# A change to a kernel

A Trainium2 kernel in Tile for eight cores. Each change is traced through the code before it is run; then its result is given, and at the end why.

## The inputs

From the reference program:

~~~python
D_MODEL = 1024
BATCH = 1
SEQ = 512
DEPTH = 2
GRID_W = 64
CTX_LEN = 256
NA_HEADS = 8
NA_HEAD_DIM = 64
NA_WIN_H = 8
NA_WIN_W = 16
DN_HEADS = 4
DN_HEAD_DIM = 128
DN_CONV = 5
DN_CHUNK = 64
FN_GROUPS = 4
FN_GROUP_DIM = 128
N_BRANCH = 3
MLP_HIDDEN = 4 * D_MODEL
ROPE_BASE = 10000.0
EPS = 1e-6
NA_W = NA_HEADS * NA_HEAD_DIM
DN_W = DN_HEADS * DN_HEAD_DIM
FN_W = FN_GROUPS * FN_GROUP_DIM
CTX_SIDE_W = 2 * NA_W + 2 * DN_W + 4 * DN_HEADS
IN_W = CTX_SIDE_W + NA_W + 2 * DN_W + FN_W + N_BRANCH * D_MODEL
SIDE_SIZES = (NA_W, NA_W, DN_W, DN_W, 2 * DN_HEADS, 2 * DN_HEADS)
REST_SIZES = (NA_W, DN_W, DN_W, FN_W, N_BRANCH * D_MODEL)
kernel_name = 'hybrid_na_deltanet_fnet_diffusion_block'
_drawn_inputs = setup_float32
def setup_float32(seed: int = 0) -> dict:
    key = jax.random.key(0)
    ks = jax.random.split(key, 24)
    f32 = jnp.float32
    d = D_MODEL
    nrm = lambda k, shape, s: jax.random.normal(k, shape, f32) * s
    a_init = jax.random.uniform(ks[0], (DEPTH, 2, DN_HEADS), f32, 1.0, 16.0)
    dt = jnp.exp(jax.random.uniform(ks[1], (DEPTH, 2, DN_HEADS), f32, math.log(1e-3), math.log(1e-1)))
    return {
        'x': nrm(ks[2], (BATCH, SEQ, d), 1.0),
        'c': nrm(ks[3], (BATCH, d), 1.0),
        'ctx': nrm(ks[4], (BATCH, CTX_LEN, d), 1.0),
        'c_ctx': nrm(ks[5], (d,), 1.0),
        'w_ada': nrm(ks[6], (DEPTH, d, 6 * d), 0.5 * d ** -0.5),
        'b_ada': nrm(ks[7], (DEPTH, 6 * d), 0.02),
        'norm1': 1.0 + nrm(ks[8], (DEPTH, d), 0.02),
        'w_in': nrm(ks[9], (DEPTH, d, IN_W), d ** -0.5),
        'conv_w': nrm(ks[10], (DEPTH, DN_CONV, 3 * DN_W), DN_CONV ** -0.5),
        'a_log': jnp.log(a_init),
        'dt_bias': dt + jnp.log(-jnp.expm1(-dt)),
        'dn_norm': 1.0 + nrm(ks[11], (DEPTH, DN_HEAD_DIM), 0.02),
        'rpb': nrm(ks[12], (DEPTH, NA_HEADS, 2 * NA_WIN_H - 1, 2 * NA_WIN_W - 1), 0.1),
        'w_na_o': nrm(ks[13], (DEPTH, NA_W, d), NA_W ** -0.5),
        'w_dn_o': nrm(ks[14], (DEPTH, DN_W, d), DN_W ** -0.5),
        'w_fn': nrm(ks[15], (DEPTH, FN_W, d), FN_W ** -0.5),
        'w_out': nrm(ks[16], (DEPTH, d, d), d ** -0.5),
        'norm2': 1.0 + nrm(ks[17], (DEPTH, d), 0.02),
        'w_mlp1': nrm(ks[18], (DEPTH, d, MLP_HIDDEN), d ** -0.5),
        'w_mlp2': nrm(ks[19], (DEPTH, MLP_HIDDEN, d), MLP_HIDDEN ** -0.5),
        'norm_f': 1.0 + nrm(ks[20], (d,), 0.02),
    }
def setup_float32(seed=0):
    import zlib
    import numpy as np
    out = dict(_drawn_inputs(seed))
    spreads = {}
    factors = {'norm1': 8.0, 'dn_norm': 8.0, 'rpb': 28.601, 'norm2': 4.918, 'norm_f': 8.287}
    for name, (base, spread) in spreads.items():
        noise = np.random.default_rng([zlib.crc32(name.encode()), seed]).standard_normal(out[name].shape)
        drawn = base * np.exp(spread * noise) if base else spread * noise
        out[name] = __import__('jax').numpy.asarray(drawn.astype(out[name].dtype))
    for name, factor in factors.items():
        out[name] = (out[name] * factor).astype(out[name].dtype)
    return out
def setup_inputs():
    return {k: jnp.asarray(v).astype(jnp.bfloat16) for k, v in setup_float32(0).items()}
~~~

## The kernel

This version passes the check below. Parts that the changes do not touch are left out, as marked.

~~~python
import numpy as np
import ml_dtypes
from contextlib import ExitStack
import concourse.bass as bass
import concourse.tile as tile
from concourse import mybir
from concourse.kernels.custom_comms.mesh import tile_mesh_reducescatter_device, tile_mesh_alltoall_device
F32 = mybir.dt.float32
I32 = mybir.dt.int32
BF = mybir.dt.bfloat16
FH = mybir.dt.float16
AF = mybir.ActivationFunctionType
ALU = mybir.AluOpType
AX = mybir.AxisListType.X
W8 = ("core_a", "core_b", "hbm")
G8 = [list(range(8))]
LAT, CTX, T = 512, 256, 768
NEG = -1.0e30
LVL = [1, 2, 4, 8, 16, 32, 64]
NF = [4, 5, 0, 1, 2, 3]
NB = [5, 4, 3, 2, 1, 0]
bfn = ml_dtypes.bfloat16
def _dbg(nc, name, ap):
    pass
def input_shard_spec():
    return {
        "x": (None, W8, None),
        "ctx": (None, W8, None),
        "a_log": (None, "hbm", ("core_a", "core_b")),
        "dt_bias": (None, "hbm", ("core_a", "core_b")),
        "rpb": (None, W8, None, None),
        "w_na_o": (None, None, W8),
        "w_fn": (None, None, W8),
        "w_mlp1": (None, None, W8),
        "w_mlp2": (None, W8, None),
    }
def _consts():
    P = np.arange(128)
# ... lines 39 to 46 left out
    lm = np.zeros((2, 128, 7, 128), np.float32)
    for n, s in enumerate(LVL):
        f = ((i // s) % 2 == 1) & ((j // s) == (i // s) - 1)
        lm[0, :, n] = f
# ... lines 51 to 61 left out
    def tdft(n):
        tt = np.arange(n)
        b = 2 * np.pi * (np.outer(tt, tt) % n) / n
        m = np.stack([np.cos(b), -np.sin(b)], 1) / np.sqrt(n)
        h = n // 2
        out = [m[:, :, q * h:(q + 1) * h].reshape(n // 128, 128, 2, h).transpose(1, 0, 2, 3) for q in range(2)]
        return np.concatenate(out, 0)
# ... lines 69 to 74 left out
    c["wmask"] = np.tile(np.stack(wm, 1), (8, 1, 1))
# ... lines 76 to 80 left out
def kernel(tc, ins, outs):
# ... lines 82 to 93 left out
    C = _consts()
    def inl(name, dt=FH):
        npdt = {FH: np.float16, BF: bfn, F32: np.float32}[dt]
        return nc.inline_tensor(np.ascontiguousarray(C[name]).astype(npdt), name="cst_%s_%s" % (name, dt))
    st = ExitStack()
    with st:
# ... lines 100 to 107 left out
        drp = st.enter_context(tc.tile_pool(name="drp", bufs=1, space=bass.MemoryType.DRAM))
        def PM(dt=F32, n=512):
            return pm.tile([128, n], dt, tag="pm", name="pm")
        def PF(dt=F32, n=512):
            return pf.tile([128, n], dt, tag="pf", name="pf")
        def PG(dt=F32, n=512):
            return pg.tile([128, n], dt, tag="pg", name="pg")
        def ct(name, shape, dt=FH, pool=cp, tag=None):
            return pool.tile(shape, dt, name=name, tag=tag or name)
        dma = nc.sync.dma_start
        V, S_, G_, PE = nc.vector, nc.scalar, nc.gpsimd, nc.tensor
# ... lines 119 to 124 left out
        W = [dict() for _ in range(2)]
        def ada_src(l):
            return ins["w_ada"][l].rearrange("(k p) n -> p k n", p=128)
        big = []
        def load_ada(l, c):
            if l == 0 and c == 1:
                big.append(wp.tile([128, 4, 8, 256], BF, name="wadab", tag="wout"))
            if l == 0 and c == 0:
                t = ap.tile([128, 8, 256], BF, name="wada", tag="yg")
            elif l == 1 and c == 2:
                t = wp.tile([128, 8, 256], BF, name="wadac", tag="w1")
            else:
                t = big[0][:, c - 1 if l == 0 else c + 2]
            if c or l:
                hold(t[:, 0, 0:1])
            off = pid * 256 if c == 0 else 2048 + pid * 512 + 256 * (c - 1)
            dma(out=t[:, :, :], in_=ada_src(l)[:, :, bass.ds(off, 256)])
            wada.append(t)
        WI = {"k": ("wA", 0, 128), "q": ("wA", 128, 128), "v": ("wA", 256, 128), "vab": ("wA", 384, 80),
              "na": ("wB", 0, 128), "fn": ("wB", 128, 128), "z": ("wB", 256, 128),
              "g2": ("wC", 0, 128), "g0": ("wC", 128, 128), "g1": ("wC", 256, 128)}
        WSZ = {"wA": 464, "wB": 384, "wC": 384}
        WCOL = {"vab": ((448, None, 16), (384, 512 + pid * 64, 64)), "k": ((0, 1024 + hd, 128),), "q": ((128, 2576 + hd, 128),),
# ... lines 148 to 150 left out
        def load_win(l, key):
            w = W[l]
            tn = WI[key][0]
            if tn not in w:
                w[tn] = wp.tile([128, 8, WSZ[tn]], BF, name="%s_%d" % (tn, l), tag=tn)
            wi = ins["w_in"][l].rearrange("(k p) n -> p k n", p=128)
            for dst, off, n in WCOL[key]:
                dma(out=w[tn][:, :, dst:dst + n], in_=wi[:, :, 2048:2064] if off is None else wi[:, :, bass.ds(off, n)])
        def load_mrg(l, hd_=False):
            w = W[l]
            t = w["wna"] = wp.tile([64, 8, 128], BF, name="wna%d" % l, tag="wna")
            if hd_:
                V.tensor_scalar(out=t[:, 0, 0:1], in0=mark["ap"][0:64], scalar1=0.0, scalar2=None, op0=ALU.mult)
            dma(out=t[:], in_=ins["w_na_o"][l].rearrange("(k p) n -> p k n", p=64))
            t = w["wfn"] = wp.tile([128, 4, 128], BF, name="wfn%d" % l, tag="wfn")
            if hd_:
                hold(t[:, 0, 0:1])
            dma(out=t[:], in_=ins["w_fn"][l].rearrange("(k p) n -> p k n", p=128))
        def load_dn(l):
            t = W[l]["wdn"] = wp.tile([128, 4, 1024], BF, name="wdn%d" % l, tag="wA")
            for c in range(2):
                hold(t[:, 2 * c, 0:1])
                dma(out=t[:, 2 * c:2 * c + 2, :], in_=ins["w_dn_o"][l].rearrange("(k p) n -> p k n", p=128)[:, 2 * c:2 * c + 2, :])
        def load_wide(l, name, src, kk, n, c):
            w = W[l]
            if name not in w:
                w[name] = wp.tile([128, kk, n], BF, name="%s_%d" % (name, l), tag=name)
            h = kk // 4
            dma(out=w[name][:, c * h:(c + 1) * h, :], in_=ins[src][l].rearrange("(k p) n -> p k n", p=128)[:, c * h:(c + 1) * h, :])
        mark = {}
        def hold(dst):
            G_.tensor_scalar(out=dst, in0=mark["ap"], scalar1=0.0, scalar2=None, op0=ALU.mult)
# ... lines 183 to 208 left out
        def cj(name, shape, dt=FH):
            t = ct(name, shape, dt)
            src = inl(name, dt)
            dma(out=t[:], in_=src[(bass.ds(jj * 128, 128),) + tuple(slice(None) for _ in shape[1:])])
            return t
# ... lines 214 to 226 left out
        def cj2(t, name):
            nd = len(t.shape)
            dma(out=t[:], in_=inl(name)[(bass.ds(jj * 128, 128),) + tuple(slice(None) for _ in range(nd - 1))])
        def load_bias(l):
            base = drp.tile([15, 64], BF, name="rb%d" % l)
            dma(out=base[:, :], in_=zero[0:15, 0:64])
            dma(out=base[:, 16:47], in_=ins["rpb"][l, 0])
            rp = drp.tile([8, 16 * 960 + 48], BF, name="rp%d" % l)
            dma(out=rp[:, 0:16 * 960].rearrange("r (y e) -> r y e", y=16), in_=base[:, :].rearrange("a b -> (a b)").unsqueeze(0).unsqueeze(0).to_broadcast([8, 16, 960]))
            br = ct("br%d" % l, [128, 8, 48], BF, tag="br")
            src = rp[:, :]
            skew = bass.AP(src.tensor, src.offset + 7 * 64 + 15, [[960 - 1, 128], [64, 8], [1, 48]])
            dma(out=br[:], in_=skew)
            bt = ct("bt%d" % l, [128, 3, 8, 32], BF, tag="bt")
            for i, u0 in enumerate((16, 8, 0)):
                G_.tensor_tensor(out=bt[:, i], in0=br[:, :, u0:u0 + 32], in1=wmask[:, i, :].unsqueeze(1).to_broadcast([128, 8, 32]), op=ALU.add)
            bias.append(bt)
        def loads(l):
            if l == 0:
                hold(rope[:, 0, 0, 0:1])
                cj2(rope, "rope")
                hold(lmask[:, 0, 0:1])
                cj2(lmask, "lmask")
                hold(wmask[:, 0, 0:1])
                dma(out=wmask[:], in_=inl("wmask", BF)[:, :, :])
                hold(zero[:, 0:1])
                load_bias(0)
                W[0]["wC"] = wp.tile([128, 8, 384], BF, name="wC_0", tag="wC")
                for key in ("g2", "g0", "g1"):
                    hold(W[0]["wC"][:, 0, WI[key][1]:WI[key][1] + 1])
                    load_win(0, key)
                hold(W[0]["wB"][:, 0, 128:129])
                load_win(0, "fn")
                hold(dftc[:, 0:1])
                dma(out=dftc[:], in_=inl("dftc")[:, :])
                hold(dftl[:, 0, 0, 0:1])
                cj2(dftl, "dftl")
                hold(dftx[:, 0, 0, 0:1])
                cj2(dftx, "dftx")
                hold(W[0]["wB"][:, 0, 256:257])
                load_win(0, "z")
                load_ada(0, 1)
                load_ada(0, 2)
                for c in range(3):
                    load_ada(1, c)
                yield
            yield
            if l == 1:
                for key in ("fn", "z", "g0", "g2", "g1"):
                    tn, c0 = WI[key][:2]
                    hold(W[1][tn][:, 0, c0:c0 + 1])
                    load_win(1, key)
                    yield
            load_mrg(l, True)
            load_dn(l)
            yield
            for nm in ("w2", "wout", "w1"):
                while nm != "w2" and "G01" not in mods1:
                    yield
                if nm == "wout" and l == 0:
                    make_dg(1, G_)
                src, kk, n = {"wout": ("w_out", 8, 1024), "w1": ("w_mlp1", 8, 512), "w2": ("w_mlp2", 4, 1024)}[nm]
                W[l][nm] = wp.tile([128, kk, n], BF, name="%s_%d" % (nm, l), tag=nm)
                for c in range(4):
                    hold(W[l][nm][:, c * (kk // 4), 0:1])
                    load_wide(l, nm, src, kk, n, c)
                    if nm == "wout" or c % 2:
                        yield
        ones = ct("ones", [128, 128], BF)
# ... lines 296 to 304 left out
        def rsqrt(out, in_, eps):
            pp, n = out.shape
            t = sp.tile([128, 8], F32, name="rsq", tag="rsq")[0:pp, 0:n]
            V.tensor_scalar(out=t, in0=in_, scalar1=eps, scalar2=None, op0=ALU.add)
            G_.tensor_tensor(out=out, in0=t, in1=mhalf[0:pp, 0:n], op=ALU.pow)
        def allgather(dst, src, pat="R p f -> S p R f"):
            with tc.collective(replica_groups=G8, shared_outs=[dst], sems=1) as cc:
                (rv,) = cc.sems
                inc = cc.remote_dma_broadcast_einops(dst, src, remote_sem=rv, repeat=pat)
                cc.wait_inc(rv, inc, acquire=[dst])
        def open_coll(outs_, n):
            return tc.collective(replica_groups=G8, shared_outs=outs_, sems=n)
        def send(cc, i, dst, src, a2a=False):
            kw = {"rearrange": "R p S f -> S p R f"} if a2a else {"repeat": "R p f -> S p R f"}
            inc = cc.remote_dma_broadcast_einops(dst, src, remote_sem=cc.sems[i], **kw)
            cc.wait_inc(cc.sems[i], inc, acquire=[dst])
# ... lines 321 to 342 left out
        def cond(parts, tx=None):
# ... lines 344 to 360 left out
            else:
                g = tx[0]
                send(*tx[1:], g[:], m[:].rearrange("p j v -> p (j v)"))
            o = 0
            for l, part in parts:
                nj = (2, 4)[part]
                def pick(chunk, v):
                    view = g[:, :, 2 * o:2 * (o + nj)].rearrange("p r (j v) -> p r j v", v=2)
                    return view[:, chunk // nj:(chunk + 8) // nj, :, v]
                def r8(a):
                    return a.rearrange("p (r j) -> p r j", j=nj)
                def AB(q, b, a, nrm):
                    A = ct("A%d%d" % (q, l), [128, 2, 8], F32)
                    B = ct("B%d%d" % (q, l), [128, 2, 8], F32)
                    for v in range(2):
                        V.scalar_tensor_tensor(out=r8(A[:, v, :]), in0=pick(a, v), scalar=1.0, in1=r8(nrm[:, l, :]), op0=ALU.add, op1=ALU.mult)
                        V.tensor_copy(r8(B[:, v, :]), pick(b, v))
                    mods[l]["AB%d" % q] = (A, B)
# ... lines 379 to 389 left out
        def make_dg(l, E):
            t = ct("dg%d" % l, [128, 3, 5, 128], tag="dg")
            if l:
                hold(t[:, 0, 0, 0:1])
            E.tensor_tensor(out=t[:], in0=identh[:].unsqueeze(1).unsqueeze(1).to_broadcast([128, 3, 5, 128]),
                            in1=cw[:, :, l, :].unsqueeze(3).to_broadcast([128, 3, 5, 128]), op=ALU.mult)
            dgs.append(t)
# ... lines 397 to 422 left out
        xsq = sp.tile([96, 1024], BF, name="xsq", tag="ytm")
        ss0 = sp.tile([96, 1], F32, name="ss0", tag="s1")
        S_.activation(xsq[:], xin[:], AF.Square, accum_out=ss0[:])
        PC = [(0, 32, 0), (32, 64, 0), (64, 96, 1)]
        def spread(p, n):
            s1 = sp.tile([96, 1], F32, name="s1", tag="s1")[0:n]
            rsqrt(s1, p, 1024 * 1e-6)
            dg1 = sp.tile([96, 96], F32, name="dg1", tag="dg1", bufs=1)[0:n, 0:n]
            V.tensor_scalar(out=dg1, in0=identf[0:n, 0:n], scalar1=s1, scalar2=32.0, op0=ALU.mult, op1=ALU.mult)
            p = PM()
            PE.matmul(p[:, 0:n], lhsT=onesf[0:n, :], rhs=dg1, start=True, stop=True)
            return p[:, 0:n]
        def norm_stats(a, b, key):
            n = b - a
            sq = sp.tile([128, 8, 96], BF, name="sqx", tag="sqx", bufs=1)[:, :, 0:n]
            S_.activation(sq, xo[:, :, a:b], AF.Square)
            p = PM()
            for k in range(8):
                PE.matmul(p[0:n, 0:1], lhsT=sq[:, k, :], rhs=ones[:, 0:1], start=(k == 0), stop=(k == 7))
            return spread(p[0:n, 0:1], n)
        def h_piece(l, q, pc, hT, r, cc, i, E=None):
            A, B = mods[l]["AB%d" % q]
            a, b, v = PC[pc]
            xa = sp.tile([128, 8, 32], F32, name="xa", tag="xa")
            (E or G_).tensor_tensor(out=xa[:], in0=xo[:, :, a:b], in1=A[:, v, :].unsqueeze(2).to_broadcast([128, 8, 32]), op=ALU.mult)
            ho = sp.tile([128, 8, 32], FH, name="ho", tag="ho", bufs=3)
            t = sp.tile([128, 8, 32], F32, name="nt", tag="nt")
            V.tensor_tensor(out=t[:], in0=xa[:], in1=r.unsqueeze(1).to_broadcast([128, 8, 32]), op=ALU.mult)
            V.tensor_tensor(out=ho[:], in0=t[:], in1=B[:, v, :].unsqueeze(2).to_broadcast([128, 8, 32]), op=ALU.add)
            send(cc, i, hT[:, pc].rearrange("p r k t -> p r (k t)"), ho[:].rearrange("p k t -> p (k t)"))
        def new_h(tag):
            return ap.tile([128, 3, 8, 8, 32], FH, name=tag, tag=tag)
        ALLS = [(0, 512), (512, 256)]
        LATS = [(0, 512)]
        def hseg(hT, k, t0):
            return hT[:, 0:2, :, k, :].rearrange("p a r t -> p r a t") if t0 == 0 else hT[:, 2, :, k, :]
        def hsub(hT, k, t0, n):
            if t0 < 512:
                return hT[:, 0:2, t0 // 64:(t0 + n) // 64, k, :].rearrange("p a r t -> p r a t")
            return hT[:, 2, (t0 - 512) // 32:(t0 - 512 + n) // 32, k, :]
        def proj(hT, w, key, segs, P):
            tn, c0, m = WI[key]
            for t0, n in segs:
                p = P()
                for k in range(8):
                    PE.matmul(p[0:m, 0:n], lhsT=w[tn][:, k, c0:c0 + m], rhs=hsub(hT, k, t0, n), start=(k == 0), stop=(k == 7))
                yield p, t0, n
        def f3(a):
            return a.rearrange("p (m i) -> p m i", i=128)
        def layer(l, hT):
            w = W[l]
            last = l == 1
            segs = LATS if last else ALLS
            TT = 512 if last else T
            nch = TT // 128
            q0 = 2 if last else 0
            R = {}
            def dn():
                vT = ap.tile([64, T], FH, name="vT", tag="vT")
                abT = ap.tile([16, T], F32, name="abT", tag="sc3")
                cin, sil = {}, {}
                for key in ("k", "q", "v"):
                    t = cin[key] = ap.tile([128, 776], FH, name="cin" + key, tag="cin" + key)
# ... lines 486 to 489 left out
                def pj(key, seg, PM=PM):
                    if last and key == "q" and seg[0]:
                        return
                    for p, t0, n in proj(hT, w, key, [seg], PM):
                        if key == "vab":
                            V.tensor_copy(abT[:, t0:t0 + n], p[64:80, 0:n])
                            S_.copy(vT[:, t0:t0 + n], p[0:64, 0:n])
                        else:
                            o = 2 if t0 == 0 else 518
                            (V.tensor_copy if key != "k" else S_.copy)(cin[key][:, o:o + n], p[:, 0:n])
                dg = dgs[l]
                def conv(key, seg, PM=PM):
                    t0, n = seg
                    if t0 == 0:
                        sil[key] = ap.tile([128, T], FH, name="sil" + key, tag="sil" + key)
                    elif last and key == "q":
                        return
                    t = sil[key]
# ... lines 508 to 511 left out
                    tt = sp.tile([128, 512], FH, name="tnh", tag="ytm")
# ... lines 513 to 516 left out
                def st6(nm, shape=(6,)):
                    return sp.tile([128] + list(shape), F32, name=nm, tag=nm)
                chk = [jT * 128 + 512, nT * 128 + 512, jT * 384, jT * 128 + 128, nT * 128 + 128, nT * 384]
                def tok(key, PM=PM):
                    t = qk[key] = ap.tile([128, 6, 128], FH, name="tm" + key, tag="cin" + key)
                    for gi in range(2):
                        s0 = max(gi * 3, q0 if key == "q" else 0)
                        s1 = gi * 3 + 3
                        p = PM()
                        for s in range(s0, s1):
                            m = s - s0
                            PE.matmul(p[:, m * 128:(m + 1) * 128], lhsT=sil[key][:, bass.ds(chk[s], 128)], rhs=identh[:], start=True, stop=True)
                        S_.copy(t[:, s0:s1, :], f3(p[:, 0:(s1 - s0) * 128]))
                        mark["ap"] = t[:, s0, 0:1]
                hv = lambda a: a.rearrange("p n (a f) -> p (n a) f", f=64)
                def rot(key, E):
                    t1 = ap.tile([128, 4, 128], FH, name="rt1" + key, tag={"k": "kT", "q": "silk"}[key])
                    t2 = ap.tile([128, 4, 128], FH, name="rt2" + key, tag={"k": "qT", "q": "silq"}[key])
                    src = qk[key][:, 2:6, :]
                    E.tensor_tensor(out=t1[:], in0=src, in1=rope[:, 0], op=ALU.mult)
                    for hf in range(2):
                        E.tensor_tensor(out=hv(t2[:])[:, :, hf * 32:hf * 32 + 32], in0=hv(src)[:, :, 32 - hf * 32:64 - hf * 32],
                                        in1=hv(rope[:, 1])[:, :, hf * 32:hf * 32 + 32], op=ALU.mult)
                    E.tensor_tensor(out=src, in0=t1[:], in1=t2[:], op=ALU.add)
# ... lines 541 to 549 left out
                sq = ap.tile([128, 128], FH, name="sqk", tag="BT")
# ... lines 551 to 560 left out
                hp = sp.tile([128, 6, 2, 2, 8], F32, name="hp", tag="hp", bufs=1)
                pv = pab[:, 0:96].rearrange("p (s m e) -> p s m e", m=2, e=8)
                for b, dst, src in ((0, slice(0, 6), slice(0, 6)), (1, slice(0, 2), slice(1, None, -1)), (1, slice(2, 6), slice(5, 1, -1))):
                    nn = dst.stop - dst.start
                    V.tensor_tensor(out=hp[:, dst, :, b, :], in0=pv[:, src], in1=hot[:, b, :].unsqueeze(1).unsqueeze(1).to_broadcast([128, nn, 2, 8]), op=ALU.mult)
                abs_ = sp.tile([128, 6, 2], F32, name="abs", tag="abs")
                V.tensor_reduce(out=abs_[:].rearrange("p s m -> p (s m)"), in_=hp[:].rearrange("p s m b e -> p (s m) (b e)"), axis=AX, op=ALU.add)
                sx, na_, ey, u, y1 = (st6(nm, (6, 2)) for nm in ("sx", "nabs", "ey", "lu", "y1"))
                g = st6("g")
# ... lines 570 to 585 left out
                kn = ap.tile([128, 6, 128], FH, name="kn", tag="kn")
                V.tensor_tensor(out=kn[:], in0=qk["k"][:], in1=rn[:, 0, :].unsqueeze(2).to_broadcast([128, 6, 128]), op=ALU.mult)
                kT = ap.tile([128, 6, 128], FH, name="kT", tag="kT")
# ... lines 589 to 609 left out
                dt_ = ap.tile([128, 6, 128], FH, name="dt_", tag="dt_")
# ... lines 611 to 623 left out
                kb = ap.tile([128, 6, 128], FH, name="kb", tag="kb")
                kt = ap.tile([128, 6, 128], FH, name="kt", tag="kt")
                G_.tensor_tensor(out=kb[:], in0=qk["k"][:], in1=ek[:, 0, :].unsqueeze(2).to_broadcast([128, 6, 128]), op=ALU.mult)
                G_.tensor_tensor(out=kt[:], in0=qk["k"][:], in1=ek[:, 1, :].unsqueeze(2).to_broadcast([128, 6, 128]), op=ALU.mult)
                qT = ap.tile([128, 6, 128], FH, name="qT", tag="qT")
                qeT = ap.tile([128, 6, 128], FH, name="qeT", tag="qeT")
                qkm = ap.tile([128, 6, 128], FH, name="qkm", tag="qkm")
                def qv():
# ... lines 632 to 641 left out
                    sq = ap.tile([128, 128], FH, name="sqq", tag="sqq")
# ... lines 643 to 658 left out
                    qe = ap.tile([128, 6, 128], FH, name="qe", tag="qe")
# ... lines 660 to 677 left out
                BT = ap.tile([128, 6, 128], FH, name="BT", tag="BT")
                BL = ap.tile([128, 7, 6, 128], FH, name="BL", tag="BL")
                X, XT, Y = [None] * 2, [None] * 2, [None] * 2
                idr = identh[:].unsqueeze(1).to_broadcast([128, 3, 128])
                def mask(s, gi, E):
                    E.tensor_tensor(out=BL[:, s, gi * 3:gi * 3 + 3], in0=BT[:, gi * 3:gi * 3 + 3], in1=lmask[:, s, :].unsqueeze(1).to_broadcast([128, 3, 128]), op=ALU.mult)
# ... lines 684 to 692 left out
                for gi in range(2):
# ... lines 694 to 696 left out
                    X[gi] = sp.tile([128, 3, 128], FH, name="X%d" % gi, tag="X%d" % gi)
                    XT[gi] = sp.tile([128, 3, 128], FH, name="XT%d" % gi, tag="XT%d" % gi)
                    V.tensor_tensor(out=X[gi][:], in0=idr, in1=f3(p[:, 0:384]), op=ALU.subtract)
                    V.tensor_tensor(out=XT[gi][:], in0=idr, in1=BL[:, 0, gi * 3:gi * 3 + 3], op=ALU.subtract)
                for lv in range(1, 7):
                    py = [None] * 2
                    for gi in range(2):
# ... lines 704 to 706 left out
                        Y[gi] = sp.tile([128, 3, 128], FH, name="Y%d" % gi, tag="Y%d" % gi)
# ... lines 708 to 711 left out
                    for gi in range(2):
                        if lv < 6:
# ... lines 714 to 716 left out
                            X2 = sp.tile([128, 3, 128], FH, name="X%d" % gi, tag="X%d" % gi)
# ... lines 718 to 723 left out
                        XT2 = sp.tile([128, 3, 128], FH, name="XT%d" % gi, tag="XT%d" % gi)
# ... lines 725 to 728 left out
                for _ in R["qv"]:
                    pass
                uu = ap.tile([128, 6, 128], FH, name="uu", tag="silk")
                wT = ap.tile([128, 6, 128], FH, name="wT", tag="silq")
# ... lines 733 to 744 left out
                for s in range(6):
# ... lines 746 to 748 left out
                    else:
                        p = PM()
                        PE.matmul(p[:, 0:128], lhsT=wT[:, s, :], rhs=Sb[:], start=True, stop=True)
                        vt = sp.tile([128, 128], FH, name="vn", tag="vn")
                        V.tensor_tensor(out=vt[:], in0=uu[:, s, :], in1=p[:, 0:128], op=ALU.subtract)
                        vn = vt[:]
                    if s < 5:
                        p = PM()
                        PE.matmul(p[:, 0:128], lhsT=kt[:, s, :], rhs=vn, start=True, stop=True)
                        Sb2 = sp.tile([128, 128], FH, name="Sb", tag="Sb")
# ... lines 759 to 774 left out
            def fill():
                qa = ap.tile([64, T], FH, name="qa", tag="qa")
                ka = ap.tile([64, T], FH, name="ka", tag="ka")
                for p, t0, n in proj(hT, w, "na", ALLS, PF):
                    if t0 < 512:
                        S_.mul(qa[:, 0:512].rearrange("p (b r c) -> p r b c", b=4, c=16)[:, t0 // 64:(t0 + n) // 64], p[0:64, 0:n].rearrange("p (r b c) -> p r b c", b=4, c=16), 0.125)
                    else:
                        S_.mul(qa[:, t0:t0 + n], p[0:64, 0:n], 0.125)
                    V.tensor_copy(ka[:, t0:t0 + n], p[64:128, 0:n])
                    yield
                R["nag"] = ap.tile([64, 8, T], FH, name="nag", tag="h2")
                R["fg"] = ap.tile([128, 8, 384], FH, name="fg", tag="fg")
                ogf = R["ogf"] = ap.tile([128, 8, 2 * NT], FH, name="og", tag="og")
                og = R["og"] = ogf[:].rearrange("p r (c t) -> p r c t", c=2)
                ygf = R["ygf"] = ap.tile([128, 8, 2 * NT], FH, name="yg", tag="yg")
                R["yg"] = ygf[:].rearrange("p r (c t) -> p r c t", c=2)
                FW = 256 if last else 384
                gt = gates()
                K0 = (0, 8, 24, 32)
                k4 = lambda t, k0: t[:, 0:512].rearrange("p (r c) -> p r c", c=64)[:, :, k0:k0 + 32]
                vna = ap.tile([128, 10, 64], FH, name="vna", tag="vna")
                vg = ap.tile([64, 4, 256], FH, name="vg", tag="nao")
                r32 = lambda t: t.rearrange("p (r c) -> p r c", c=32)
                G_.tensor_copy(r32(vg[:, 0]), k4(R["vT"], 0))
                V.tensor_copy(r32(vg[:, 1]), k4(R["vT"], 8))
                V.tensor_copy(r32(vg[:, 2]), k4(R["vT"], 24))
                G_.tensor_copy(r32(vg[:, 3]), k4(R["vT"], 32))
                p = PF(FH, 1024)
                for n in range(10):
                    src = vg[:, n // 2, n % 2 * 128:n % 2 * 128 + 128] if n < 8 else R["vT"][:, (n - 4) * 128:(n - 3) * 128]
                    PE.transpose(p[:, n * 64:n * 64 + 64], src, identh[0:64, 0:64])
                S_.copy(vna[:], p[:, 0:640].rearrange("p (n d) -> p n d", d=64))
                yield
                na = ap.tile([64, T], FH, name="nao", tag="nao")
                for n in range(nch):
                    p = pS.tile([128, 512], F32, name="pS", tag="pS")
                    qs = qa[:, n * 128:(n + 1) * 128]
                    if n < 4:
                        PE.matmul(p[:, 0:256], lhsT=qs, rhs=k4(ka, K0[n]), start=True, stop=False)
                        PE.matmul(p[:, 0:256], lhsT=identb[:], rhs=bias[l][:, (0, 1, 1, 2)[n]].rearrange("p a b -> p (a b)"), start=False, stop=True)
                    PE.matmul(p[:, 256:512], lhsT=qs, rhs=ka[:, 512:768], start=True, stop=True)
                    k0 = 0 if n < 4 else 2
                    scr = p[:, k0 * 128:512]
                    mx = sp.tile([128, 1], F32, name="mx", tag="mx")
                    V.tensor_reduce(out=mx[:], in_=scr, axis=AX, op=ALU.max, negate=True)
                    e = sp.tile([128, 512], FH, name="e", tag="e")
                    sm = sp.tile([128, 1], F32, name="sm", tag="sm")
                    S_.activation(e[:, k0 * 128:512], scr, AF.Exp, bias=mx[:], accum_out=sm[:])
                    rs = sp.tile([128, 1], F32, name="rs", tag="rs")
                    V.reciprocal(rs[:], sm[:])
                    V.tensor_scalar(out=e[:, k0 * 128:512], in0=e[:, k0 * 128:512], scalar1=rs[:], scalar2=None, op0=ALU.mult)
                    yield
                    if n == 0:
                        if l == 0:
                            cond([(0, 1), (1, 0), (1, 1)])
                            mods1["G01"] = True
                        opened()
                        yield
                    pt = PF(FH, 1024)
                    for k in range(k0, 4):
                        PE.transpose(pt[:, k * 128:(k + 1) * 128], e[:, k * 128:(k + 1) * 128], identh[:])
                    PT = sp.tile([128, 4, 128], FH, name="PT", tag="PT")
                    S_.copy(PT[:, k0:4, :], f3(pt[:, k0 * 128:512]))
                    p = PF()
                    for k in range(k0, 4):
                        PE.matmul(p[0:64, 0:128], lhsT=vna[:, 2 * n + k if k < 2 else 6 + k, :], rhs=PT[:, k, :], start=(k == k0), stop=(k == 3))
                    if n < 4:
                        S_.copy(na[:, 0:512].rearrange("p (r b c) -> p b r c", b=4, c=16)[:, n], p[0:64, 0:128].rearrange("p (r c) -> p r c", c=16))
                    else:
                        S_.copy(na[:, n * 128:(n + 1) * 128], p[0:64, 0:128])
                    yield
                R["na"] = na
            def fourier():
                uT = ap.tile([128, T], FH, name="uT", tag="vT")
                for p, t0, n in proj(hT, w, "fn", segs, PF):
                    V.tensor_copy(uT[:, t0:t0 + n], p[:, 0:n])
                    yield
                uc = ap.tile([128, 6, 2, 128], FH, name="uc", tag="sc3")
                for n in range(0, nch, 2):
                    p = PF()
                    for m in range(2):
                        PE.matmul(p[:, m * 256:m * 256 + 256], lhsT=uT[:, (n + m) * 128:(n + m + 1) * 128], rhs=dftc[:], start=True, stop=True)
                    S_.copy(uc[:, n:n + 2], p[:].rearrange("p (n a d) -> p n a d", a=2, d=128))
                    yield
                fpay = ap.tile([128, 384], FH, name="fpay", tag="fpay")
                p = PF()
                for n in range(4):
                    for a in range(2):
                        PE.matmul(p[:, 0:256], lhsT=uc[:, n, a, :], rhs=dftl[:, n, a, :], start=(n == 0 and a == 0), stop=(n == 3 and a == 1))
                FW = 256
                if not last:
                    FW = 384
                    for n in range(2):
                        for a in range(2):
                            PE.matmul(p[:, 256:384], lhsT=uc[:, 4 + n, a, :], rhs=dftx[:, n, a, :], start=(n == 0 and a == 0), stop=(n == 1 and a == 1))
                S_.copy(fpay[:, 0:FW], p[:, 0:FW])
                R["fpay"] = fpay
                yield
            def zgate():
                opf = R["opf"] = ap.tile([128, 8, 2 * NT], FH, name="opay", tag="opay")
                R["opay"] = opf[:].rearrange("p r (c t) -> p r c t", c=2)
                tn, c0, m = WI["z"]
                p = PG()
                for k in range(8):
                    PE.matmul(p[:, 0:256], lhsT=w[tn][:, k, c0:c0 + m], rhs=hT[:, 0:2, bass.ds(kz, 4), k, :].rearrange("p a r t -> p r a t"), start=(k == 0), stop=(k == 7))
                ZW = 256
                if not last:
                    ZW = 384
                    for k in range(8):
                        PE.matmul(p[:, 256:384], lhsT=w[tn][:, k, c0:c0 + m], rhs=hT[:, 2, bass.ds(kz, 4), k, :], start=(k == 0), stop=(k == 7))
                zt = ap.tile([128, 384], FH, name="zt", tag="fpay")
                zs = ap.tile([128, 384], F32, name="zs", tag="zs")
                S_.activation(zt[:, 0:ZW], p[:, 0:ZW], AF.Tanh, scale=0.5)
                V.scalar_tensor_tensor(out=zs[:, 0:ZW], in0=zt[:, 0:ZW], scalar=1.0, in1=p[:, 0:ZW], op0=ALU.add, op1=ALU.mult)
                for hf in range(2):
                    for a, b, c in ((0, 64, 0), (64, 96, 256))[:1 if last else 2]:
                        V.tensor_scalar(out=R["opay"][:, hf * 4:hf * 4 + 4, 1, a:b], in0=zs[:, c:c + 4 * (b - a)].rearrange("p (r t) -> p r t", r=4), scalar1=dnw[:, l:l + 1], scalar2=0.5 * 128.0 ** 0.5, op0=ALU.mult, op1=ALU.mult)
                yield
            def merge_na(t0, n, p):
                for r in range(8):
                    PE.matmul(p[:, 0:n], lhsT=w["wna"][:, r, :], rhs=R["nag"][:, r, t0:t0 + n], start=(r == 0), stop=(r == 7))
            def merge_fn(t0, n, p):
                cs_ = slice(0, 256) if t0 == 0 else slice(256, 384)
                for k in range(4):
                    PE.matmul(p[:, 0:n], lhsT=w["wfn"][:, k, :], rhs=R["fg"][:, 2 * k:2 * k + 2, cs_], start=(k == 0), stop=(k == 3))
            def gated(b, t0, n, p):
                g = R["gate"][:, b, t0:t0 + n]
                V.scalar_tensor_tensor(out=g, in0=g, scalar=R["one"][:], in1=p[:, 0:n], op0=ALU.add, op1=ALU.mult)
            def both(t0, n):
                yo = R["ypay"][:, :, 0, 0:64] if t0 == 0 else R["ypay"][:, :, 0, 64:96]
                V.tensor_tensor(out=yo, in0=R["gate"][:, 0, t0:t0 + n].rearrange("p (s t) -> p s t", s=8), in1=R["gate"][:, 2, t0:t0 + n].rearrange("p (s t) -> p s t", s=8), op=ALU.add)
            def gates():
                gate = R["gate"] = ap.tile([128, 3, T], FH, name="gate", tag="gate")
                R["ypf"] = ap.tile([128, 8, 2 * NT], FH, name="ypay", tag="ypay")
                ypay = R["ypay"] = R["ypf"][:].rearrange("p r (c t) -> p r c t", c=2)
                cnt = [0]
                def PX():
                    cnt[0] += 1
                    return PF() if cnt[0] > 4 and cnt[0] % 2 else PG()
                for b in (0, 2, 1):
                    for p, t0, n in proj(hT, w, "g%d" % b, [(0, 256), (256, 256), (512, 256)][:2 if last else 3], PX):
                        if b != 1:
                            S_.activation(gate[:, b, t0:t0 + n], p[:, 0:n], AF.Tanh, scale=0.5)
                        else:
                            o = ypay[:, t0 // 64:t0 // 64 + 4, 1, 0:64] if t0 < 512 else ypay[:, :, 1, 64:96]
                            S_.activation(o, p[:, 0:n].rearrange("p (r t) -> p r t", t=64 if t0 < 512 else 32), AF.Tanh, scale=0.5)
                        yield
            NT = 64 if last else 96
            def opened():
                nag, fg, ogf, ygf, FW = R["nag"], R["fg"], R["ogf"], R["ygf"], 256 if last else 384
                R["coll"] = open_coll([nag[:, :, 0:TT], fg[:, :, 0:FW], ogf[:], ygf[:]], 4)
                R["cc"] = R["coll"].__enter__()
            def stream():
                NA, FN, Z, GA = fill(), fourier(), zgate(), gates()
                for _ in range(4):
                    yield next(NA, None)
                yield from Z
                tog = 0
                live = True
                while live:
                    live = False
                    for g in (NA, FN):
                        try:
                            next(g)
                            live = True
                            yield
                        except StopIteration:
                            pass
                        if "fpay" in R and "fs" not in R:
                            R["fs"] = 1
                            send(R["cc"], 1, R["fg"][:, :, 0:256 if last else 384], R["fpay"][:, 0:256 if last else 384])
                send(R["cc"], 0, R["nag"][:, :, 0:TT], R["na"][:, 0:TT])
                yield from GA
            chain, ld = stream(), loads(l)
            def pri():
                it = dn()
                while True:
                    with tc.high_priority(offset=100):
                        kf = next(it, None)
                    if kf is None:
                        return
                    yield kf
            for i, kf in enumerate(pri()):
                next(ld, None)
                n = kf + (i % 2 if kf else 0)
                if kf and "qv" in R and next(R["qv"], 1) is None:
                    n -= 1
                if "qv" in R:
                    for _ in range(n):
                        next(chain, None)
            og, yg = R["og"], R["yg"]
            send(R["cc"], 2, R["ogf"][:], R["opf"][:], True)
            for _ in chain:
                pass
            ms_ = tc.manual_schedule(engines={mybir.EngineType.PE})
            ms_.__enter__()
            hp = lambda: tc.high_priority(offset=1000)
            with hp():
                osum = ap.tile([128, 4, 96], F32, name="osum", tag="cink")[:, :, 0:NT]
                ov = og[:, :, 0].rearrange("p (h j) t -> p h j t", j=2)
                V.tensor_tensor(out=osum, in0=ov[:, :, 0, :], in1=ov[:, :, 1, :], op=ALU.add)
                one = R["one"] = sp.tile([128, 1], F32, name="one", tag="one")
                V.tensor_scalar(out=one[:], in0=osum[:, 0, 0:1], scalar1=0.0, scalar2=1.0, op0=ALU.mult, op1=ALU.add)
                osq = ap.tile([128, 4, 96], BF, name="osq", tag="cinq")[:, :, 0:NT]
                V.tensor_tensor(out=osq, in0=osum, in1=osum, op=ALU.mult)
                p = PM()
                for h in range(4):
                    PE.matmul(p[0:NT, h:h + 1], lhsT=osq[:, h, :], rhs=ones[:, 0:1], start=True, stop=True)
                ro = sp.tile([96, 4], F32, name="ro", tag="ro")[0:NT]
                rsqrt(ro, p[0:NT, 0:4], 128 * 1e-6)
                V.tensor_tensor(out=osum, in0=osum, in1=og.rearrange("p (h j) c t -> p j h c t", j=2)[:, bass.ds(zsel, 1), :, 1, :].rearrange("p a h t -> p (a h) t"), op=ALU.mult)
                dg4 = ap.tile([96, 4, 96], F32, name="dg4", tag="cinv")[0:NT, :, 0:NT]
                V.tensor_tensor(out=dg4, in0=identf[0:NT, 0:NT].unsqueeze(1).to_broadcast([NT, 4, NT]), in1=ro.unsqueeze(2).to_broadcast([NT, 4, NT]), op=ALU.mult)
            pn = {}
            for t0, n in segs:
                pn[t0] = PF()
                merge_na(t0, n, pn[t0])
            with hp():
                p = PM()
                PE.matmul(p[:, 0:4 * NT], lhsT=onesf[0:NT, :], rhs=dg4, start=True, stop=True)
                od = ap.tile([128, 4, 96], FH, name="od", tag="kb")[:, :, 0:NT]
                V.tensor_tensor(out=od, in0=osum, in1=p[:, 0:4 * NT].rearrange("p (h t) -> p h t", h=4), op=ALU.mult)
            for t0, n in segs:
                p = PG() if t0 == 0 else PM()
                merge_fn(t0, n, p)
                gated(0, t0, n, pn[t0])
                gated(2, t0, n, p)
                both(t0, n)
            send(R["cc"], 3, R["ygf"][:], R["ypf"][:], True)
            R["coll"].__exit__(None, None, None)
            for _ in ld:
                pass
            ya = ap.tile([128, 8, 96], FH, name="ya", tag="kt")
            for mh in range(2):
                p = PM()
                for m in range(4):
                    for h in range(4):
                        PE.matmul(p[:, m * 96:m * 96 + NT], lhsT=w["wdn"][:, h, (mh * 4 + m) * 128:(mh * 4 + m + 1) * 128], rhs=od[:, h, :], start=(h == 0), stop=(h == 3))
                pv = p[:, 0:384].rearrange("p (k t) -> p k t", t=96)[:, :, 0:NT]
                tm = sp.tile([128, 4, 96], F32, name="ytm", tag="ytm")[:, :, 0:NT]
                ms = slice(mh * 4, mh * 4 + 4)
                V.scalar_tensor_tensor(out=tm, in0=yg[:, ms, 1, 0:NT], scalar=1.0, in1=pv, op0=ALU.add, op1=ALU.mult)
                V.tensor_tensor(out=ya[:, ms, 0:NT], in0=tm, in1=yg[:, ms, 0, 0:NT], op=ALU.add)
            ms_.__exit__(None, None, None)
            if l == 0:
                mark["ap"] = ya[:, 0, 0:1]
                W[1]["wC"] = wp.tile([128, 8, 384], BF, name="wC_1", tag="wC")
                W[1]["wA"] = wp.tile([128, 8, 464], BF, name="wA_1", tag="wA")
                W[1]["wB"] = wp.tile([128, 8, 384], BF, name="wB_1", tag="wB")
                for key in ("k", "vab", "q", "v", "na"):
                    tn, c0_ = WI[key][:2]
                    hold(W[1][tn][:, 0, c0_:c0_ + 1])
                    load_win(1, key)
            G1 = mods[l]["G0"]
            npc = 2 if last else 3
            po = []
            for mh in range(2):
                p = PM()
                for m in range(4):
                    for k in range(8):
                        PE.matmul(p[:, m * 96:m * 96 + NT], lhsT=w["wout"][:, k, (mh * 4 + m) * 128:(mh * 4 + m + 1) * 128], rhs=ya[:, k, 0:NT], start=(k == 0), stop=(k == 7))
                pv = p[:, 0:384].rearrange("p (k t) -> p k t", t=96)
                for a, b, v in ((0, 64, 0), (64, 96, 1))[:2 if not last else 1]:
                    tm = sp.tile([128, 4, 64], F32, name="gx", tag="nt")
                    V.tensor_tensor(out=tm[:, :, 0:b - a], in0=pv[:, :, a:b], in1=G1[:, v, mh * 4:mh * 4 + 4].unsqueeze(2).to_broadcast([128, 4, b - a]), op=ALU.mult)
                    V.tensor_tensor(out=xo[:, mh * 4:mh * 4 + 4, a:b], in0=xo[:, mh * 4:mh * 4 + 4, a:b], in1=tm[:, :, 0:b - a], op=ALU.add)
            if l == 0:
                _dbg(nc, "x1", xo[:])
            h2 = new_h("h2")
            r = norm_stats(0, NT, "w%d" % NT)
            with open_coll([h2[:, 0:npc]], npc) as cc:
                for pc in range(npc):
                    a, b, v = PC[pc]
                    h_piece(l, 1, pc, h2, r[:, a:b], cc, pc)
            h1 = R["h1"] = ap.tile([128, 4, 3, 256], BF, name="h1", tag="gate")
            G2 = mods[l]["G1"]
            if not last:
                hn = new_h("hT")
            def mlp(pc, mid=None):
                for hh in range(2):
                    p = PM()
                    for c in range(2):
                        for k in range(8):
                            PE.matmul(p[:, c * 256:c * 256 + 256], lhsT=w["w1"][:, k, (hh * 2 + c) * 128:(hh * 2 + c + 1) * 128], rhs=h2[:, pc, :, k, :], start=(k == 0), stop=(k == 7))
                    rl = sp.tile([128, 512], BF, name="rl", tag="ytm")
                    S_.activation(rl[:], p[:], AF.Relu)
                    V.tensor_tensor(out=h1[:, hh * 2:hh * 2 + 2, pc, :], in0=rl[:].rearrange("p (c t) -> p c t", c=2), in1=rl[:].rearrange("p (c t) -> p c t", c=2), op=ALU.mult)
                if mid:
                    mid()
                mp = ap.tile([128, 8, 8, 32], BF, name="mp", tag=("yg", "fg", "yg")[pc])
                for dh in range(4):
                    p = (PF, PF, PG)[dh % 3]()
                    for c in range(2):
                        dd = dh * 2 + c
                        for hc in range(4):
                            PE.matmul(p[:, c * 256:c * 256 + 256], lhsT=w["w2"][:, hc, dd * 128:(dd + 1) * 128], rhs=h1[:, hc, pc, :], start=(hc == 0), stop=(hc == 3))
                    S_.copy(mp[:, :, dh * 2:dh * 2 + 2, :].rearrange("p s c t -> p c s t"), p[:].rearrange("p (c s t) -> p c s t", c=2, s=8))
                R["mp"] = mp
            def reduce(pc):
                p = R["mr%d" % pc] = PF()
                for r in range(8):
                    PE.matmul(p[:, 0:256], lhsT=identb[:], rhs=R["mg"][pc][:, r, :], start=(r == 0), stop=(r == 7))
            def update(pc, cc=None, ci=0):
                a, b, v = PC[pc]
                tm = sp.tile([128, 8, 32], F32, name="g2x", tag="nt")
                V.tensor_tensor(out=tm[:], in0=R["mr%d" % pc][:, 0:256].rearrange("p (d t) -> p d t", d=8), in1=G2[:, v, :].unsqueeze(2).to_broadcast([128, 8, 32]), op=ALU.mult)
                V.tensor_tensor(out=xo[:, :, a:b], in0=xo[:, :, a:b], in1=tm[:], op=ALU.add)
                if l == 0 and pc == 2:
                    _dbg(nc, "x2", xo[:])
                if not last:
                    r = norm_stats(a, b, str(pc))
                    h_piece(1, 0, pc, hn, r, cc, ci, V)
            def rows_out(pc):
                a, b, v = PC[pc]
                sq = sp.tile([128, 8, 96], BF, name="sqx", tag="sqx", bufs=1)[:, :, 0:32]
                S_.activation(sq, xo[:, :, a:b], AF.Square)
                xa = sp.tile([128, 8, 32], BF, name="hf", tag="hf")
                V.tensor_tensor(out=xa[:], in0=xo[:, :, a:b], in1=nrmf.unsqueeze(2).to_broadcast([128, 8, 32]), op=ALU.mult)
                p = PM()
                for k in range(8):
                    PE.matmul(p[0:32, 0:1], lhsT=sq[:, k, :], rhs=mean[:, 0:1], start=(k == 0), stop=(k == 7))
                r = sp.tile([128, 96], F32, name="rr", tag="rr")[0:32, 0:1]
                rsqrt(r, p[0:32, 0:1], 1e-6)
                p = PM(BF, 1024)
                for k in range(8):
                    PE.transpose(p[0:32, k * 128:(k + 1) * 128], xa[:, k, :], identb[:])
                return p, r
            def store(pc, p, r, cc, ci):
                fo = sp.tile([32, 1024], BF, name="fo", tag="ytm")
                S_.mul(fo[:, 0:512], p[0:32, 0:512], r)
                V.tensor_scalar(out=fo[:, 512:1024], in0=p[0:32, 512:1024], scalar1=r, scalar2=None, op0=ALU.mult)
                fa = R["fa"][pc]
                send(cc, ci, fa[:, :, :], fo[:])
                dma(out=outs[0][0].rearrange("(r a t) d -> a t r d", a=2, t=32)[pc], in_=fa[:, :, :])
            mgb = ap.tile([128, 2, 8, 256], BF, name="mgb", tag="BL")
            mg0 = ap.tile([128, 8, 256], BF, name="mg0", tag="ypay")
            R["mg"] = [mg0, mgb[:, 0], mgb[:, 1]]
            mgs = [mg0[:], mgb[:, 0], mgb[:, 1]][:npc]
            if last:
                fat = wp.tile([64, 8, 1024], BF, name="fat", tag="wout")
                R["fa"] = [fat[pc * 32:pc * 32 + 32] for pc in range(2)]
                dst = [fat[:]]
            else:
                dst = [hn[:]]
            def rs(cc, pc):
                send(cc, pc, mgs[pc], R["mp"][:].rearrange("p s d t -> p s (d t)"), True)
            mlp(0)
            with open_coll(mgs + dst, 4 if last else 6) as cc:
                rs(cc, 0)
                if l == 0:
                    mark["ap"] = h2[:, npc - 1, 0, 0, 0:1]
                    hold(zero[:, 0:1])
                    load_bias(1)
                def fin(pc):
                    with tc.high_priority(offset=100):
                        reduce(pc)
                        update(pc, cc, 3 + pc)
                mlp(1, None if last else (lambda: fin(0)))
                rs(cc, 1)
                if last:
                    with tc.manual_schedule(engines={mybir.EngineType.PE}):
                        reduce(0)
                        update(0)
                        t0 = rows_out(0)
                        reduce(1)
                        store(0, *t0, cc, 2)
                        update(1)
                        store(1, *rows_out(1), cc, 3)
                else:
                    mlp(2, lambda: fin(1))
                    rs(cc, 2)
                    reduce(2)
                    update(2, cc, 5)
            return None if last else hn
        hT = new_h("hT")
        r0 = spread(ss0[:], 96)
        with open_coll([hT[:]], 3) as cc:
            for pc in (0, 1, 2):
                h_piece(0, 0, pc, hT, r0[:, PC[pc][0]:PC[pc][1]], cc, pc, V)
        late_consts(hT[:, 0, 0, 0, 0:1])
        mark["ap"] = hT[:, 1, 0, 0, 0:1]
        W[0]["wB"] = wp.tile([128, 8, 384], BF, name="wB_0", tag="wB")
# ... lines 1157 to 1163 left out
~~~

## The check

Each version is built for the chip and then run in the instruction-level simulator with its race detector on. The run must end, and the outputs must be finite and agree with the reference within bounds. A version can fail by a data race, a semaphore race, a deadlock, NaN or inf, wrong values, a read of memory that it has not written, or a refusal by the build. The simulator fills memory that was never written with NaN and refuses most reads of bytes that still belong to an earlier tile. Tile gives a tile its slot at its first write; tiles of one tag take their slots in the order in which the code first writes them, while other ready work may be reordered; a deadlock over slots is found when the kernel is built.

## Change 1, to the kernel above

~~~diff
--- before.py
+++ after.py
@@ -940,11 +940,10 @@
                             yield
                         except StopIteration:
                             pass
-                        if "fpay" in R and "fs" not in R:
-                            R["fs"] = 1
-                            send(R["cc"], 1, R["fg"][:, :, 0:256 if last else 384], R["fpay"][:, 0:256 if last else 384])
                 send(R["cc"], 0, R["nag"][:, :, 0:TT], R["na"][:, 0:TT])
-                yield from GA
+                for i, _ in enumerate(GA):
+                    R["ga"] = i + 1
+                    yield
             chain, ld = stream(), loads(l)
             def pri():
                 it = dn()
@@ -963,12 +962,19 @@
                     for _ in range(n):
                         next(chain, None)
             og, yg = R["og"], R["yg"]
-            send(R["cc"], 2, R["ogf"][:], R["opf"][:], True)
-            for _ in chain:
-                pass
+            hp = lambda: tc.high_priority(offset=1000)
+            with hp():
+                send(R["cc"], 2, R["ogf"][:], R["opf"][:], True)
+            nga = 6 if last else 9
+            while "fs" not in R or R.get("ga", 0) < nga - 4:
+                if R.get("ga", 0) < nga - 4:
+                    next(chain)
+                if "fpay" in R and "fs" not in R:
+                    R["fs"] = 1
+                    send(R["cc"], 1, R["fg"][:, :, 0:256 if last else 384], R["fpay"][:, 0:256 if last else 384])
             ms_ = tc.manual_schedule(engines={mybir.EngineType.PE})
             ms_.__enter__()
-            hp = lambda: tc.high_priority(offset=1000)
+            next(chain, None)
             with hp():
                 osum = ap.tile([128, 4, 96], F32, name="osum", tag="cink")[:, :, 0:NT]
                 ov = og[:, :, 0].rearrange("p (h j) t -> p h j t", j=2)
@@ -985,6 +991,8 @@
                 V.tensor_tensor(out=osum, in0=osum, in1=og.rearrange("p (h j) c t -> p j h c t", j=2)[:, bass.ds(zsel, 1), :, 1, :].rearrange("p a h t -> p (a h) t"), op=ALU.mult)
                 dg4 = ap.tile([96, 4, 96], F32, name="dg4", tag="cinv")[0:NT, :, 0:NT]
                 V.tensor_tensor(out=dg4, in0=identf[0:NT, 0:NT].unsqueeze(1).to_broadcast([NT, 4, NT]), in1=ro.unsqueeze(2).to_broadcast([NT, 4, NT]), op=ALU.mult)
+            for _ in chain:
+                pass
             pn = {}
             for t0, n in segs:
                 pn[t0] = PF()
~~~

### Trace

1. The hunks in order.
 - Hunk 1, in `stream()`: the send on `cc.sems[1]` (`fpay` to `fg`) is removed, and `yield from GA` becomes a counted loop that writes `R["ga"]`.
 - Hunk 2: `hp` is defined earlier; send 2 (`opf` to `ogf`) goes under `hp()`; `nga` is 6 or 9. A `while` advances `chain` and issues send 1. One further `next(chain, None)` follows `ms_.__enter__()`.
 - Hunk 3: the rest of `chain` is drained after `dg4`, before `pn`. The tags concerned are `pf`, `pg`, `pm`, `gate`, `ypay`, `fpay`, `fg`, `opay` and `og`.

2. The count comes first. `gates()` loops over `b in (0, 2, 1)`, and `proj` yields once per segment. Layer 0 has three segments of 256, so 9 yields; layer 1 takes `[:2]`, so 6. That equals `nga = 6 if last else 9`. `fill` also holds `gt = gates()`, but a generator that is never advanced runs no line, so `gate` and `ypay` are not made twice.

3. Can the new `while` raise or spin? In layer 0 the threshold is 5. If the main loop left `chain` inside the NA/FN alternation, `R.get("ga", 0)` is 0, so each trip runs `next(chain)`. On the trip where FN stores `R["fpay"]`, send 1 follows and `fs` is set. Further trips finish NA, issue send 0, and give ga = 1 up to 5. Four gate pieces are then left, so the bare `next(chain)` never meets an exhausted generator.

 If the main loop had already reached ga = 7, the first test is true only because `fs` is missing. No `next` runs, `fpay` is present because GA starts only after FN ends, send 1 is issued, and the loop stops. With the chain exhausted (ga = 9) the path is the same. In layer 1 the threshold is 2 and at least 5 pieces precede nothing else, so it also ends. `R` is fresh per layer (`R = {}`), so no old `fs` or `ga` survives.

4. Is the collective open before each send? `opened()` sits in `fill` after the first softmax tile, and sets `R["cc"]`. Old send 2 also used `R["cc"]` directly after the `pri()` loop, with the chain in the same state, since hunk 1 removes a send and not a trip: the `yield` after `next(g)` still stands, so the number of `next(chain, None)` calls maps to the same NA, FN and GA pieces. `opf` comes from `zgate`, which runs before the alternation. Send 1 needs FN finished, which `"fpay" in R` tests.

5. Does a consumer now come before its send in program order? `merge_na` reads `nag`; send 0 lies before the first GA yield, and the `while` ends only with ga at 2 or 5 or more. `merge_fn` reads `fg`; send 1 is forced by `"fs" not in R`. `og` is read by `osum` after send 2. Each `send` ends with `cc.wait_inc(..., acquire=[dst])` on its own semaphore index, so changing the order among indices 0, 1 and 2 shares no count. Every index is still sent once per layer, and send 3 still follows `both`.

6. `fpay` is sent later than before, so its slot lives longer. Tag `fpay` is used by `zt` and then `fpay`. `zt` is last read by the `scalar_tensor_tensor` in `zgate`, before FN writes `fpay`. The next writer of that tag is the following layer's `zt`. Nothing between FN's end and send 1 asks for tag `fpay`, so send 1 reads the right bytes and no slot waits on itself.

7. Gate data: who writes it before the reads? In layer 0 the pieces are b=0 (3), b=2 (3), b=1 (3). Up to four are left: the last b=2 segment and three b=1 segments. One is emitted before `osum`, three after `dg4`. In layer 1 three are left: b=2, b=1, b=1. The readers are `gated` and `both`, and send 3 reads `ypf`; all come after `for _ in chain: pass`. The b=1 writes go to `ypay[:, :, 1, ...]` and `both` writes index 0, which are disjoint.

8. Can the PE order under `manual_schedule` deadlock? The order is now: one gate piece, the `osq` matmuls, three gate pieces (two in layer 1), `merge_na`, the `onesf` matmul, `merge_fn`, and then the `wdn` matmuls as before. The `osq` matmuls wait for `osum`, which waits for send 2 from all cores. Does any core's send 2 need a PE instruction behind `osq`? Its payload is `opay`: column 1 is written in `zgate`, column 0 by `dn`, both emitted before `ms_.__enter__()`. So every core's send 2 depends only on earlier work, and the stall ends. The gate pieces behind it delay nothing that send 2 needs.

9. PSUM slots for the moved pieces. `PX` gives `PF` for counts 5, 7 and 9, otherwise `PG`. In layer 0 piece 6 is PG, 7 PF, 8 PG, 9 PF. Each is read only by its own Tanh on ScalarE, so it frees without any later PE work. `pn[0]` and `pn[512]` take `PF` after piece 9 and stay live over `merge_fn`, which uses `PG` and `PM`, the same holding pattern as before. The `osq` tile is `PM`, freed by `rsqrt`'s VectorE add; the next `PM` comes after it in PE order. No cycle appears. The Trainium skill's PSUM page demands that engines be kept apart per bank and quadrant; here Tile draws the semaphore from each matmul to its Tanh, and different live tiles have different banks.

10. Does `high_priority(offset=1000)` on send 2 remove a dependency? It alters heap order only; the read of `opf` and the acquisition of `ogf` remain tracked. Should its wait block an issuing queue ahead of sends 0 and 1, it waits for peers' send 2, which needs neither of those. All eight cores run one program, so no core waits on another's send 0 or 1 there.

11. Could VectorE or GpSimd block in order? `osum` may sit early in VectorE's queue, but the moved gate pieces use PE and ScalarE only. `rsqrt` puts `pow` on GpSimd behind `osum`; send 2's own `opay` work precedes it by dependency. The new lines introduce no operand whose engine or memory is unusual; the matmuls and Tanh calls are unchanged.

12. Tags `cink`, `cinq`, `cinv` are first written in the same order as before, since gate pieces use none of them. `R["gate"]` and `ypay` are created on GA's first trip, always before the `while` ends, and `h1` on tag `gate` and `mg0` on tag `ypay` come much later. The inner lines of `dn` are left out, but no moved line alters them.

13. Weighing: no fault was found. The riskiest new thing is gate matmuls placed behind a collective-dependent `osq` in fixed PE order; it is closed by `opay` being complete from work emitted before the manual block. The forecast is a pass, with the rest of the doubt in how the builder orders the prioritised send.

Verdict before the run: it passes the check (chance of passing: 85 in 100).

### Result

The version passed the check.

## Why change 1 passed

A near version read memory that it had not written, or went out of bounds:

~~~text
concourse.bass_interp.WorkerFailure: Worker process crashed during simulation: 1 (exit code 1), 2 (exit code 1), 3 (exit code 1), 4 (exit code 1), 5 (exit code 1), 6 (exit code 1), 7 (exit code 1), 8 (exit code 1)
Worker 1 raised RuntimeError: Attempt to read data for sbuf tensor fg_2667 (id: 381) accessed memory that's potentially conflicting with
- mp_2011 (line 1071, id: 287)
(The other workers' errors are in this exception's `raised`, and on stderr.)
~~~

From that version to this one:

~~~diff
--- before.py
+++ after.py
@@ -967,6 +967,7 @@
                 send(R["cc"], 2, R["ogf"][:], R["opf"][:], True)
             nga = 6 if last else 9
-            while R.get("ga", 0) < nga - 4:
-                next(chain)
+            while "fs" not in R or R.get("ga", 0) < nga - 4:
+                if R.get("ga", 0) < nga - 4:
+                    next(chain)
                 if "fpay" in R and "fs" not in R:
                     R["fs"] = 1
@@ -974,5 +975,5 @@
             ms_ = tc.manual_schedule(engines={mybir.EngineType.PE})
             ms_.__enter__()
-            next(chain)
+            next(chain, None)
             with hp():
                 osum = ap.tile([128, 4, 96], F32, name="osum", tag="cink")[:, :, 0:NT]
~~~

The weak spot is the moved send of `fpay`. `fg` lives in tag `fg`, the tag that `mlp` also gives to `mp` for `pc` 1. Its bytes reach this core's `fg` only through the cores' send 1. `cc.wait_inc` only declares the coming count and executes nothing by default; only its `acquire=[dst]` makes `merge_fn`'s read wait for them.

In the near version the loop ran only `while R.get("ga", 0) < nga - 4`, with the send inside its body. If the loop over `pri()` had already advanced the chain so that `ga` was `nga - 4` or more, the body never ran and send 1 was never issued. `merge_fn` then read an `fg` that nobody had written. The message fits: reading `fg_2667` met bytes of `mp_2011`, the earlier tile of that tag. The message names tiles only, but the code gives the rest: in each layer `fg` comes before `mp`, so an `fg` over an `mp` is layer 1's over layer 0's, and `merge_fn` is the only reader of `fg` in the printed code.

The line that keeps it right is `while "fs" not in R or ...`: the loop cannot end before the send. `if R.get("ga", 0) < nga - 4: next(chain)` keeps that extra trip from advancing the chain, and `next(chain, None)` would tolerate an exhausted one. The rule, that a read of an earlier tile's bytes is refused, is the checker's; the writer is missing by the code.

On a chip. No chip run of this version is shown, and a pass in the simulator leaves that open.

The trace in hindsight. Step 3 decided it: it took the case where the main loop already stands at ga = 7 and showed that `"fs" not in R` still forces the send; step 5 tied `merge_fn` to it.

The bare `next(chain)` of step 3 is the one inside the `while`; its guard, ga below `nga - 4`, keeps it from an exhausted generator, so that claim holds. The later `next(chain, None)` would tolerate one, but here it meets none, since gate pieces are left in both layers. The same step's "at least 5 pieces precede nothing else" is no valid reason for layer 1: GA has 6 pieces there, `ga` is already 3 when the `while` begins, and the loop ends because its one trip issues send 1 and sets `fs`. Step 10 allows for send 2's wait to block an issuing queue; its `cc.wait_inc` does not, since it holds no engine by default.

The pass settles, for the simulator, the doubt over the prioritised send and the PE order of step 8. Steps 6 and 12 lean on tags whose `dn` lines are partly left out.

To carry over. When a send moves from inside a generator into a loop with its own exit test, check that the loop cannot be skipped or left before the send has run, taking the case where the generator is already past the threshold.
